# A change to a kernel

A Trainium2 kernel in raw Bass. Each change is traced through the code before it is run; then its result is given, and at the end why.

## The inputs

From the reference program:

~~~python
D_MODEL = 1024
BATCH = 1
SEQ = 512
DEPTH = 2
GLA_HEADS = 4
GLA_DK = 64
GLA_DV = 128
GLA_GATE_RANK = 16
GLA_GATE_TEMP = 16.0
GLA_CHUNK = 64
NSA_HEADS = 8
NSA_KV_GROUPS = 2
NSA_HPG = NSA_HEADS // NSA_KV_GROUPS
NSA_DH = 64
NSA_CMP_BLOCK = 32
NSA_CMP_STRIDE = 16
NSA_CMP_HIDDEN = 128
NSA_SEL_BLOCK = 64
NSA_TOPN = 16
NSA_WINDOW = 512
NSA_QBLOCK = 128
NSA_BRANCHES = 3
SGU_WIDTH = 2 * D_MODEL
SGU_GROUPS = 8
SGU_CHUNK = 128
FFN_HIDDEN = 4 * D_MODEL
NORM_EPS = 1e-6
NEG_BIG = -1e30
POS_BIG = 1e30
EVEN_PROJ_SIZES = (GLA_HEADS * GLA_DK, GLA_HEADS * GLA_DK, GLA_HEADS * GLA_DV, GLA_GATE_RANK, GLA_HEADS * GLA_DV, NSA_HEADS * NSA_DH, NSA_KV_GROUPS * NSA_DH, NSA_KV_GROUPS * NSA_DH, NSA_KV_GROUPS * NSA_DH, NSA_KV_GROUPS * NSA_DH, NSA_KV_GROUPS * NSA_DH, NSA_KV_GROUPS * NSA_DH, NSA_HEADS * NSA_BRANCHES)
EVEN_PROJ_WIDTH = sum(EVEN_PROJ_SIZES)
EVEN_MIX_WIDTH = GLA_HEADS * GLA_DV + NSA_HEADS * NSA_DH
DEPTH_2 = 1
HEAD_DIM = 64
N_HEADS_B = 4
def setup_inputs(seed=0):
    out = dict(first_inputs(seed))
    for name, value in second_inputs(seed + 1).items():
        if name != "x":
            out[name + "_2"] = value
    return out
def setup_inputs(seed=0):
    import zlib
    import numpy as np
    out = dict(_drawn_inputs(seed))
    spreads = {}
    factors = {'nsa_gate_b': 4.701,
     'o_ln_g': 3.8,
     'o_ln_b': 8.0,
     'b_ada_2': 6.216,
     'norm_mix_2': 8.0,
     'norm_ffn_2': 8.0,
     'norm_final_2': 2.781}
    for name, (base, spread) in spreads.items():
        noise = np.random.default_rng([zlib.crc32(name.encode()), seed]).standard_normal(out[name].shape)
        drawn = base * np.exp(spread * noise) if base else spread * noise
        out[name] = jnp.asarray(drawn.astype(out[name].dtype))
    for name, factor in factors.items():
        out[name] = (out[name] * factor).astype(out[name].dtype)
    return out
~~~

## The kernel

This version passes the check below. Parts that the changes do not touch are left out, as marked.

~~~python
from contextlib import ExitStack
import numpy as np
import concourse.bass as bass
from concourse import mybir
F32 = mybir.dt.float32
F32R = mybir.dt.float32r
I32 = mybir.dt.int32
ALU = mybir.AluOpType
ACT = mybir.ActivationFunctionType
AX = mybir.AxisListType
P = 128
SEQ, D = 512, 1024
NT = SEQ // P
# ... lines 14 to 18 left out
GQ, GK, GV, GLR, GR, NQ, KC = 0, 256, 512, 1024, 1040, 1552, 2064
KS, VS, KW, VW, NG = 2320, 2448, 2576, 2704, 2832
GLA_HEADS, CH = 4, 64
RANK = 16
NG_COLS = 24
CMP_N, CMP_STRIDE, CMP_BLOCK = 31, 16, 32
# ... lines 25 to 34 left out
    def link(self, instruction):
        instruction.then_inc(self.semaphore, 1)
        self.n = self.n + 1
        self.engine.wait_ge(self.semaphore, self.n)
    def enter(self, it, links):
        self.base, self.links = self.n, links
        self.n = it * links + self.base
    def leave(self, turns):
        self.n = self.base + turns * self.links
class Stage:
# ... lines 45 to 51 stand in the diff
             ("f1_up0", 6, 2), ("f1_down0", 6, 0), ("f1_up1", 6, 2), ("f1_down1", 6, 0),
             ("f1_up2", 4, 2), ("f1_down2", 4, 0),
             ("s_qk", 8, 2), ("s_v", 4, 2), ("s_small", 1, 1), ("s_upa", 1, 8), ("s_upb", 1, 8),
             ("s_ga", 4, 2), ("s_gb", 4, 2), ("s_out", 4, 0),
             ("g_up0", 12, 2), ("g_down0", 6, 0), ("g_up1", 10, 2), ("g_down1", 5, 0)]
    stages, n, u, done = {}, 0, 0, 0
    for name, count, units in order:
        stages[name] = Stage(n, count, u, done, units or 1)
        n += count
        u += count * units
        done += count * units if units else count + 3
    return stages, n, u
def program(nc, A, out, stop=None):
    S, N_TILES, N_UNITS = plan()
    TWO_PIECES = (S["e_cols"].first + 7, S["e_v"].first + 2, S["e_small"].first)
# ... lines 67 to 80 left out
    with ctx:
# ... lines 82 to 98 left out
        small = sb("small", [P, 64])
# ... lines 100 to 104 left out
        branch_gate = sb("branch_gate", [P, NT, NG_COLS])
# ... lines 106 to 112 left out
        def place(name, shape, at_kb, dt=F32):
            stack = ExitStack()
            if at_kb:
                arena[0] += 1
                stack.enter_context(nc.sbuf_tensor(f"pad{arena[0]}", [P, int(at_kb * KB_)], F32))
            t = stack.enter_context(nc.sbuf_tensor(name, shape, dt))
            stack.close()
            return t
        W_, M_, R_, E_, X_, Y_ = 0, 4, 20, 24, 34, 66
        work = place("work", [P, 2, SEQ], W_)
        m = place("m", [P, NT, D], M_)
# ... lines 124 to 131 left out
        k_s = place("k_s", [P, 2, SEQ], Y_ + 24)
        k_w = place("k_w", [P, 2, SEQ], Y_ + 28)
        x_c = place("x_c", [P, 4, SEQ], Y_ + 32)
# ... lines 135 to 140 stand in the diff
        gla_mask = place("gla_mask", [P, P], Y_ + 59)
        keep = place("keep", [P, SEQ], Y_ + 60)
        cmp_hid = place("cmp_hid", [P, 4, 32], Y_ + 62)
# ... lines 144 to 150 stand in the diff
        state = place("state", [P, 2, 8, P], M_ + 8)
        state_flat = place("state_flat", [P, 2, SEQ], M_ + 8)
        gn_inv = place("gn_inv", [P, 2, SEQ], M_ + 12)
        w_gate = place("w_gate", [P, 256], R_)
        gate_rows = place("gate_rows", [P, NG_COLS], R_ + 1)
        cmp_pos = place("cmp_pos", [P, 2, 16], R_ + 1.25)
# ... lines 157 to 159 left out
        prob = place("prob", [P, 2, 1280], E_)
        prob_n = place("prob_n", [P, 2, 1152], E_)
# ... lines 162 to 166 left out
        w_s = place("w_s", [P, 8, P], E_)
# ... lines 168 to 175 left out
        bias_near = place("bias_near", [P, SLOTS, 256], W_)
# ... lines 177 to 186 left out
        ps = ctx.enter_context(nc.psum_tensor("ps", [P, 8, 512], F32))
        ps_flat = ps[:, :, :].rearrange("p b c -> p (b c)")
        def sem(name):
            return ctx.enter_context(nc.semaphore(name))
        w_loaded = [sem("w_loaded_even"), sem("w_loaded_odd")]
        w_hi_ready, w_lo_ready = sem("w_hi_ready"), sem("w_lo_ready")
# ... lines 193 to 223 stand in the diff
        w_e, w_eo = rows(A["e_w_in"][0]), rows(A["e_w_out"][0])
        w_f1, w_f2 = [rows(A["ffn_w1"][l]) for l in range(2)], [rows(A["ffn_w2"][l]) for l in range(2)]
        w_o, w_oo = rows(A["o_w_in"][0]), rows(A["o_w_out"][0])
# ... lines 227 to 233 left out
        PASSES = ["e_out", "f0_down0", "f0_down1", "f0_down2", "o_out", "f1_down0", "f1_down1",
                  "f1_down2", "s_out", "g_down0", "g_down1"]
        order = ["E", "F0", "O", "F1", "S", "G"]
        last = order.index(stop) if stop else 5
        def runs(phase):
            return order.index(phase) <= last
# ... lines 240 to 280 left out
        def _(sp):
            def load(n, slot, pieces):
                if not isinstance(n, int) or n >= 2:
                    sp.wait_ge(w_lo_ready, n - 1)
                for dst, src in pieces:
                    sp.dma_start(dst, src).then_inc(w_loaded[slot], 16)
# ... lines 287 to 292 left out
            def load_listed(name, w, cols):
                for i, c in enumerate(cols):
                    s = (S[name].first + i) % 2
                    load(S[name].first + i, s, [(by8(w_raw, s), w[:, :, c:c + 256])])
            def load_rows(name, w, first_chunk):
# ... lines 298 to 301 left out
                tiles(sp, st, body)
            def load_pairs(name, w, first_block):
                st = S[name]
                with sp.Fori(0, st.count // 2) as it:
# ... lines 306 to 308 left out
            def row(src):
                sp.dma_start(row_gain[:, :], src.partition_broadcast(P)).then_inc(rows_loaded, 16)
            sp.dma_start(h[:, :, :], A["x"][0].rearrange("(t p) d -> p t d", p=P)).then_inc(x_loaded, 16)
            load_listed("e_cols", w_e, [GQ, GK, GR, GR + 256, NQ, NQ + 256, KC])
            two = [(S["e_cols"].first + 7, KS, KW), (S["e_v"].first + 2, VS, VW)]
            def load_two(n, a, b):
                s = n % 2
                load(n, s, [(by8(w_raw, s)[:, :, 0:P], w_e[:, :, a:a + P]),
                            (by8(w_raw, s)[:, :, P:2 * P], w_e[:, :, b:b + P])])
# ... lines 318 to 331 stand in the diff
            if runs("F0"):
                load_cols("f0_up0", w_f1[0], 0)
            def mlp_loads(l, rows_before, h_before, src):
                load_rows(f"f{l}_down0", w_f2[l], 0)
                sp.wait_ge(h_ready, h_before)
                row(src)
# ... lines 338 to 343 left out
            if runs("O"):
                load_cols("o_u", w_o, 0)
                sp.wait_ge(h_ready, 8)
                sp.dma_start(b_s_row[:, :, :].rearrange("p g t -> p (g t)"),
# ... lines 348 to 350 left out
                sp.wait_ge(y_ready, 16)
# ... lines 352 to 375 left out
            for t in range(NT):
                sp.wait_ge(final_done, t + 1)
                sp.dma_start(out[0].rearrange("(t p) d -> p t d", p=P)[:, t, :],
                             (m if runs("G") else h)[:, t, :]).then_inc(stored, 16)
            sp.wait_ge(stored, 16 * NT)
        @block.gpsimd
        def _(pool):
# ... lines 383 to 395 left out
            nc.gpsimd.memset(ones[:, :], 1.0).then_inc(consts_made, 1)
            n_squares = [0]
            def rstds(count):
                for _ in range(count):
# ... lines 400 to 403 left out
                    chain.link(nc.gpsimd.tensor_scalar(ss[:, c:c + 1], ss[:, c:c + 1], EPS, None, ALU.add))
# ... lines 405 to 407 left out
            chain.link(nc.gpsimd.affine_select(out=gla_mask[:, :], in_=gla_mask[:, :], compare_op=ALU.is_ge, fill=0.0,
                                               base=0, pattern=[[1, P]], channel_multiplier=-1))
            chain.link(nc.gpsimd.affine_select(out=gla_mask[:, CH:P], in_=gla_mask[:, CH:P], compare_op=ALU.is_ge,
# ... lines 411 to 423 stand in the diff
                if cc:
                    pool.wait_ge(ada_mm, cc)
                for k in range(DK):
# ... lines 427 to 432 left out
            def ada_use(k):
# ... lines 434 to 440 left out
                add = nc.gpsimd.tensor_tensor(ada_acc[:, :], ada_acc[:, :], ada_w[:, s, :], ALU.add)
                chain.link(add)
                if k == DK - 1:
                    pool.sem_inc(ada_sum, 1)
            if runs("F0"):
                pool.wait_ge(c_ready, 1)
# ... lines 447 to 449 left out
            if runs("O"):
# ... lines 451 to 454 left out
                last_.then_inc(s_masks, 1)
                for t in range(NT):
                    pool.wait_ge(ln_stat, t + 1)
                    chain.link(nc.gpsimd.tensor_scalar(mv[:, t, 1:2], mv[:, t, 1:2], EPS, None, ALU.add))
                    nc.gpsimd.tensor_tensor(mv[:, t, 1:2], mv[:, t, 1:2], neg_half[:, 0:1],
                                            ALU.pow).then_inc(ln_rstd, 1)
# ... lines 461 to 464 left out
            if runs("S"):
                pool.wait_ge(mm_done, S["s_v"].done)
                nc.gpsimd.iota(dist_i[:, :], pattern=[[-1, SEQ]], base=SEQ - P, channel_multiplier=1)\
                    .then_inc(f_made, 1)
                pool.wait_ge(f_made, 2)
# ... lines 470 to 473 left out
                nc.gpsimd.affine_select(out=far_neg[:, 0, :], in_=far_neg[:, 0, :], compare_op=ALU.is_ge, fill=NEG,
                                        base=DILATED[0][0] - (SEQ - P), pattern=[[1, SEQ]],
                                        channel_multiplier=-1).then_inc(f_made, 1)
# ... lines 477 to 480 left out
        def _(act):
            chain = Chain(act, act_chain)
            def split_hi(n, slot, arrived, used):
                act.wait_ge(w_loaded[slot], arrived)
                if not isinstance(used, int) or used > 0:
                    act.wait_ge(mm_done, used)
                nc.scalar.activation(w_hi[:, slot, :], w_raw[:, slot, :], ACT.Copy).then_inc(w_hi_ready, 1)
            def split_next(st, i, q, it):
                n = st.first + q + 1
                if isinstance(i, int) and st.first + i + 1 >= N_TILES:
                    return
                if isinstance(i, int) and isinstance(it, int):
                    n = st.first + i + 1
                    split_hi(n, n % 2, loaded(n), i * st.per + st.done)
                else:
                    split_hi(i + (st.first + 1), n % 2, it * (loaded(n + 2) - loaded(n)) + loaded(n),
                             i * st.per + st.done)
            def unit_wait(st, i, f, per=2):
                act.wait_ge(mm_done, i * per + (st.done + f + 1))
# ... lines 500 to 509 left out
            def splits(name):
                tiles(act, S[name], lambda i, q, it: split_next(S[name], i, q, it))
# ... lines 512 to 517 left out
            def transposed_hi(p):
                for k in range(DK):
                    if p < 4:
                        act.wait_ge(xt_done, DK * p + k + 1)
                        src, gain = ps[:, k, :], col_gain[:, p, k:k + 1]
                        nc.scalar.activation(x_hi[:, k, :], src, ACT.Copy, scale=gain).then_inc(x_hi_ready, 1)
                    else:
                        act.wait_ge(xt_value, DK * (p - 4) + k + 1)
                        nc.scalar.activation(x_hi[:, k, :], work[:, k % 2, :], ACT.Copy).then_inc(x_hi_ready, 1)
            def bank_pair(t):
                return ps_flat[:, t * 1024:(t + 1) * 1024]
            def post(pass_no, e, partial, h_before, p):
                for t in range(NT):
                    if partial:
                        act.wait_ge(m_added, m_adds[pass_no] + t + 1)
                    else:
                        act.wait_ge(mm_done, sum_done(pass_no, t))
                        chain.link(nc.scalar.activation(m[:, t, :], bank_pair(t), ACT.Copy))
                    square_m(t, e + t, m[:, t, :], bank_pair(t)).then_inc(squares, 1)
                for t in range(NT):
                    act.wait_ge(h_ready, h_before + t + 1)
                    square_m(t, e + NT + t, h[:, t, :], m[:, t, :]).then_inc(squares, 1)
            def copy_sum(pass_no):
                for t in range(NT):
                    act.wait_ge(mm_done, sum_done(pass_no, t))
                    nc.scalar.activation(m[:, t, :], bank_pair(t), ACT.Copy).then_inc(acc_free, 1)
            def cload(dst, src, s=consts_loaded):
                act.dma_start(dst, src, allow_slow_non_contiguous=True).then_inc(s, 16)
# ... lines 546 to 563 left out
            for x in range(2):
                for par in range(2):
                    src = A["nsa_cmp_pos"][0, x].rearrange("(a b) d -> b d a", b=2)
# ... lines 567 to 570 left out
            nc.scalar.activation(small[:, 0:1], h[:, 0, 0:1], ACT.Copy).then_inc(bank_free, 4)
            nc.scalar.activation(small[:, 1:2], h[:, 0, 0:1], ACT.Copy).then_inc(ex_done, 2)
            nc.scalar.activation(small[:, 2:3], h[:, 0, 0:1], ACT.Copy).then_inc(pt_done, 2)
# ... lines 574 to 578 left out
            for i in range(8):
                split_next(st, i, 0, i // 2)
                for f in range(2):
                    u, b_ = 2 * i + f, (st.unit + 2 * i + f) % 4
                    act.wait_ge(mm_done, st.done + u + 1)
                    src = ps[:, b_, :]
                    if u < 2 or 8 <= u < 12:
                        o = nc.scalar.activation(e_t[:, u, :], src, ACT.Copy, scale=HD ** -0.5)
                    elif u < 4:
                        o = nc.scalar.activation(e_t[:, u, :], src, ACT.Copy)
                    elif u < 8:
                        o = nc.scalar.activation(e_t[:, u, :], src, ACT.Silu)
                    elif u < 14:
                        x = u - 12
                        for g in range(2):
                            lo = ps[g * HD:(g + 1) * HD, b_, :]
                            nc.scalar.activation(x_c[0:HD, 2 * x + g, :], lo, ACT.Copy)
                            o = nc.scalar.activation(x_c[HD:P, 2 * x + g, 0:SEQ - 1], lo[:, 1:SEQ], ACT.Copy)
                    else:
                        k_dst = k_s if u == 14 else k_w
                        for g in range(2):
                            for half in range(2):
# ... lines 601 to 614 stand in the diff
            nc.scalar.activation(f_row[0:RANK, :], ps[0:RANK, st.unit % 4, :], ACT.Copy).then_inc(bank_free, 1)
            act.wait_ge(mm_done, st.done + 2)
# ... lines 617 to 638 stand in the diff
                chain.link(nc.scalar.activation(t1[:, b_, :], cum[:, b_, :], ACT.Abs))
# ... lines 640 to 645 stand in the diff
                nc.scalar.activation(t1[:, b_, :], cum[:, b_, :], ACT.Exp).then_inc(gla_exp, 1)
                act.wait_ge(gla_ops, 2 * b_ + 1)
# ... lines 648 to 653 stand in the diff
                nc.scalar.activation(k_end_t[:, v % 2, :], ps[:, 6 + v % 2, 0:P], ACT.Copy).then_inc(gla_ket, 1)
                act.wait_ge(gla_o, v + 1)
                nc.scalar.activation(o_gla[:, 2 * b_:2 * b_ + 2, t * P:(t + 1) * P],
                                     ps[:, 4:6, 0:P],
                                     ACT.Copy).then_inc(gla_oe, 1)
# ... lines 659 to 667 left out
            def exps_nsa(kind, U, su, half, t, it):
                s, nk = su % 2, P * (t + 1)
                st_ = att_stat[:, s, :]
                nc.scalar.activation(prob_n[:, s, 0:CMP_N], small_scores(s, CMP_N), ACT.Exp,
                                     bias=st_[:, 3:4])
                nc.scalar.activation(prob_n[:, s, P:P + nk], ps[:, 2 * s, 0:nk], ACT.Exp,
                                     bias=st_[:, 4:5], accum_out=st_[:, 7:8])
                return nc.scalar.activation(prob_n[:, s, P + nk:P + 2 * nk], ps[:, 2 * s + 1, 0:nk], ACT.Exp,
                                            bias=st_[:, 5:6], accum_out=st_[:, 8:9])
            def exps_dil(kind, U, su, half, t, it):
                s, nk, n0 = su % 2, P * (t + 1), P * min(2, t + 1)
                st_ = att_stat[:, s, :]
                nc.scalar.activation(prob[:, s, 0:n0], small_scores(s, n0), ACT.Exp,
                                     bias=st_[:, 4:5], accum_out=st_[:, 7:8])
                nc.scalar.activation(prob[:, s, n0:n0 + nk], ps[:, 2 * s, 0:nk], ACT.Exp,
                                     bias=st_[:, 4:5], accum_out=st_[:, 8:9])
                return nc.scalar.activation(prob[:, s, n0 + nk:n0 + 2 * nk], ps[:, 2 * s + 1, 0:nk], ACT.Exp,
                                            bias=st_[:, 4:5], accum_out=st_[:, 9:10])
            def exps_fox(kind, U, su, half, t, it):
                s, nk = su % 2, P * (t + 1)
                st_ = att_stat[:, s, :]
                return nc.scalar.activation(prob[:, s, 0:nk], ps[:, 2 * s, 0:nk], ACT.Exp,
                                            bias=st_[:, 4:5], accum_out=st_[:, 7:8])
            def attention(kind, exps):
                order_ = list(kind.turns())
                def body(it):
                    def exp_unit(su):
                        half, t, g0 = order_[su]
                        act.wait_ge(mx_done, it * kind.units + (kind.unit + su + 1))
# ... lines 697 to 699 left out
                    for su, (half, t, g0) in enumerate(order_):
                        n = kind.key_tiles(t)
                        for g in range(groups(n)):
                            width = P * min(4, n - 4 * g)
                            act.wait_ge(tr_done, it * kind.groups + (kind.group + g0 + g + 1))
                            nc.scalar.activation(prob_t[:, (g0 + g) % 2, 0:width], ps[:, 5 + (g0 + g) % 2, 0:width],
                                                 ACT.Copy).then_inc(pt_done, 1)
# ... lines 707 to 712 left out
            def mlp_up(l, part):
                st, base = S[f"f{l}_up{part}"], h2_base(f"f{l}_{part}")
                def turn(i, q, it):
                    split_next(st, i, q, it)
                    for f in range(2):
                        unit_wait(st, i, f)
                        act.wait_ge(h2_ready, i * 2 + (base + f + 1))
                        nc.scalar.activation(work[:, f, :], ps[:, bank(st, q, f), :], ACT.Relu).then_inc(bank_free, 1)
# ... lines 721 to 731 left out
            if runs("F0"):
                nc.scalar.activation(c_col[:, :], c_col[:, :], ACT.Silu).then_inc(c_ready, 1)
                mlp_layer(0, 1, 12)
            if runs("O"):
                act.dma_start(w_s[:, :, :], A["o_w_s"][0].rearrange("g t s -> t g s")).then_inc(sgu_loaded, 16)
                transposed_hi(2)
                for half in range(2):
                    act.wait_ge(ws_mm, half + 1)
                    nc.scalar.activation(w_st[:, 4 * half:4 * half + 4, :].rearrange("p g t -> p (g t)"),
                                         ps[:, 4 + half, :], ACT.Copy).then_inc(ws_copied, 1)
# ... lines 742 to 807 left out
            if runs("G"):
                transposed_hi(5)
                for part in range(2):
                    st, base, up_base = S[f"g_up{part}"], h2_base(f"g_{part}"), 12 * part
                    def turn(i, q, it, st=st, base=base, up_base=up_base):
                        split_next(st, i, q, it)
                        for f in range(2):
                            if q == 0:
                                unit_wait(st, i, f)
                                act.wait_ge(h2_ready, it * 2 + (base + f + 1))
                                nc.scalar.activation(work[:, f, :], ps[:, bank(st, q, f), :],
                                                     ACT.Silu).then_inc(bank_free, 1)
                            else:
                                act.wait_ge(up_ready, it * 2 + (up_base + f + 1))
                                act.sem_inc(bank_free, 1)
# ... lines 823 to 826 left out
                for t in range(NT):
                    act.wait_ge(h_ready, 20 + t + 1)
                    square_m(t, 40 + t, h[:, t, :], m[:, t, :]).then_inc(squares, 1)
        @block.vector
        def _(dve):
            chain = Chain(dve, dve_chain)
            def split_lo(n, slot):
                dve.wait_ge(w_hi_ready, n + 1)
                nc.vector.tensor_tensor(w_lo[:, slot, :], w_raw[:, slot, :], w_hi[:, slot, :].bitcast(F32),
                                        ALU.subtract).then_inc(w_lo_ready, 1)
            def split_next(st, i, q):
                if isinstance(i, int) and st.first + i + 1 >= N_TILES:
                    return
                split_lo(i + (st.first + 1), (st.first + q + 1) % 2)
            def splits(name):
                tiles(dve, S[name], lambda i, q, it: split_next(S[name], i, q))
            def taken(st, i, f, per=2):
                dve.wait_ge(bank_free, i * per + (4 + st.unit + f + 1))
# ... lines 845 to 852 left out
            def transposed_lo(p):
# ... lines 854 to 860 left out
                def value(k):
                    dve.wait_ge(xt_done, DK * p + k + 1)
                    nc.vector.tensor_scalar(work[:, k % 2, :], ps[:, k, :], col_gain[:, p, k:k + 1],
                                            col_bias[:, p - 4, k:k + 1], ALU.mult, ALU.add).then_inc(xt_value, 1)
# ... lines 865 to 873 left out
            def post(pass_no, e, partial, row_no):
                if partial:
                    add_sum(pass_no, False)
                dve.wait_ge(rows_loaded, 16 * row_no)
                for t in range(NT):
# ... lines 879 to 882 left out
                    nc.vector.tensor_tensor(h[:, t, :], h[:, t, :], m[:, t, :], ALU.add).then_inc(h_ready, 1)
                normed(e + NT)
            def add_sum(pass_no, free):
                for t in range(NT):
                    dve.wait_ge(mm_done, sum_done(pass_no, t))
                    add = nc.vector.tensor_tensor(m[:, t, :], m[:, t, :], bank_pair(t), ALU.add)
                    add.then_inc(m_added, 1)
# ... lines 890 to 892 left out
            nc.vector.memset(small[:, 16:17], 0.0).then_inc(h2_ready, 2)
            nc.vector.memset(small[:, 17:18], 0.0).then_inc(gate_used, 2)
            nc.vector.memset(small[:, 18:19], 0.0).then_inc(o_done, 2)
            normed(0)
# ... lines 897 to 903 stand in the diff
            nc.vector.tensor_tensor(branch_gate[:, :, :], branch_gate[:, :, :],
                                    gate_rows[:, :].unsqueeze(1).broadcast_to([P, NT, NG_COLS]),
                                    ALU.add).then_inc(gates_added, 1)
            dve.wait_ge(e_masks, 1)
            for b_ in range(2):
# ... lines 909 to 912 left out
                chain.link(nc.vector.tensor_tensor_scan(cum[:, b_, :], keep[:, :], cum[:, b_, :], 0.0,
                                                        ALU.mult, ALU.add))
                dve.sem_inc(gla_log, 1)
                c3 = cum[:, b_, :].rearrange("p (n c) -> p n c", c=CH)
# ... lines 917 to 928 stand in the diff
                    dve.wait_ge(gla_o, v - 1)
                for j in range(2):
# ... lines 931 to 936 stand in the diff
                b_, t = divmod(v, 4)
                if v + 1 < 8:
                    keep_causal(v + 1)
                dve.wait_ge(gla_ds, v + 1)
                for c in range(2):
                    n = 2 * t + c
                    if n + 1 < 8:
                        chain.link(nc.vector.scalar_tensor_tensor(
                            state[:, b_, n + 1, :], state[:, b_, n, :], chunk_decay[:, b_, n:n + 1],
                            ps[:, 2 + c, 0:P], ALU.mult, ALU.add))
                dve.sem_inc(gla_s, 1)
            def inverse(hd):
# ... lines 949 to 951 left out
                chain.link(nc.vector.tensor_scalar(gn_inv[:, hd % 2, :], ps[:, 6 + hd % 2, :], 1.0 / P, EPS,
                                                   ALU.mult, ALU.add))
# ... lines 954 to 1029 left out
            def attention(kind, maxes, scale, hi, lo, first_block, links):
                order_ = list(kind.turns())
                def body(it):
# ... lines 1033 to 1038 left out
                    def take_out(su):
# ... lines 1040 to 1042 left out
                        src = out_bank(su % 2, half).unsqueeze(1)
# ... lines 1044 to 1228 left out
            if runs("G"):
# ... lines 1230 to 1249 left out
                dve.wait_ge(rows_loaded, 16 * 5)
                for t in range(NT):
                    dve.wait_ge(mm_done, sum_done(10, t))
                    chain.link(nc.vector.tensor_tensor(m[:, t, :], m[:, t, :], bank_pair(t), ALU.add))
                    chain.link(nc.vector.tensor_tensor(m[:, t, :], m[:, t, :], g2_row[:, :], ALU.mult))
                    nc.vector.tensor_tensor(h[:, t, :], h[:, t, :], m[:, t, :], ALU.add).then_inc(h_ready, 1)
# ... lines 1256 to 1260 left out
            else:
                for t in range(NT):
                    dve.wait_ge(h_ready, {"E": 4, "F0": 8, "O": 12, "F1": 16, "S": 20}[stop])
                    nc.vector.memset(small[:, 20 + t:21 + t], 0.0).then_inc(final_done, 1)
        @block.tensor
        def _(pe):
# ... lines 1267 to 1277 left out
            def turned(name, body=None):
                st = S[name]
                def turn(i, q, it):
# ... lines 1281 to 1283 left out
                    for f in range(2):
                        b_ = (st.unit + 2 * q + f) % 4
                        pe.wait_ge(bank_free, i * 2 + (st.unit + f + 1))
# ... lines 1287 to 1290 left out
                        o.then_inc(mm_done, 1)
                tiles(pe, st, turn)
            def straight(name):
                st = S[name]
                def turn(i, q, it):
                    s = (st.first + q) % 2
                    pe.wait_ge(w_lo_ready, i + (st.first + 1))
                    hi, lo = by8(w_hi, s), by8(w_lo, s)
                    for t in range(NT):
                        b_ = (st.unit + 2 * q + t // 2) % 4
                        if t % 2 == 0:
                            pe.wait_ge(bank_free, i * 2 + (st.unit + t // 2 + 1))
                        for k in range(DK):
                            toks = slice(t * P, (t + 1) * P)
                            o = mm3(ps[:, b_, (t % 2) * 256:(t % 2) * 256 + 256], x_hi[:, k, toks], x_lo[:, k, toks],
                                    hi[:, k, :], lo[:, k, :], k == 0, k == DK - 1)
                        if t % 2:
                            o.then_inc(mm_done, 1)
                tiles(pe, st, turn)
            def summed(name, pass_no, a_hi, a_lo, ready=None, base=0):
                st = S[name]
                def turn(i, s, first, last_):
# ... lines 1313 to 1316 left out
                    for t in range(NT):
# ... lines 1318 to 1324 left out
                        if last_ or t == NT - 1:
                            o.then_inc(mm_done, 1)
                for i in range(st.count):
                    turn(i, (st.first + i) % 2, i == 0, i == st.count - 1)
            def all_units(name):
                st = S[name]
                per = 2
                pe.wait_ge(bank_free, 4 + st.unit + st.count * per)
            pe.wait_ge(consts_made, 1)
# ... lines 1334 to 1340 stand in the diff
            pe.wait_ge(bank_free, st.unit + 1)
            hi, lo = by8(w_hi, s), by8(w_lo, s)
            for k in range(DK):
                o = mm3(ps[:, st.unit % 4, :], hi[:, k, 0:P], lo[:, k, 0:P], x_hi[:, k, :], x_lo[:, k, :],
                        k == 0, k == DK - 1)
            o.then_inc(mm_done, 1)
            pe.wait_ge(bank_free, st.unit + 2)
            for t in range(NT):
                toks = slice(t * P, (t + 1) * P)
                for k in range(DK):
# ... lines 1351 to 1374 stand in the diff
                    nc.tensor.matmul(ps[half * HD:(half + 1) * HD, 5, 32 * g:32 * g + CMP_N], cmp_w2[:, 0, :],
                                     cmp_hid[:, g, 0:CMP_N], start=True, stop=True)
            for g in range(2):
                o = nc.tensor.matmul(ps[0:CMP_N, 5, 64 + HD * g:64 + HD * (g + 1)], cmp_hid[:, 2 + g, 0:CMP_N],
# ... lines 1379 to 1385 stand in the diff
                if t == 0:
                    pe.wait_ge(gla_ops, 2 * b_ + 2)
                if v:
# ... lines 1389 to 1397 left out
            for v in range(8):
                b_, t = divmod(v, 4)
# ... lines 1400 to 1658 left out
~~~

## The check

Each version is built for the chip and then run in the instruction-level simulator with its race detector on. The run must end, and the outputs must be finite and agree with the reference within bounds. A version can fail by a data race, a semaphore race, a deadlock, NaN or inf, wrong values, a read of memory that it has not written, or a refusal by the build. The simulator fills memory that was never written with NaN and refuses most reads of bytes that still belong to an earlier tile.

## Change 1, to the kernel above

~~~diff
--- before.py
+++ after.py
@@ -45,7 +45,7 @@
     def __init__(self, first, count, unit, done, per):
         self.first, self.count, self.unit, self.done, self.per = first, count, unit, done, per
 def plan():
-    order = [("e_cols", 8, 2), ("e_v", 3, 2), ("e_small", 1, 2), ("e_out", 4, 0),
+    order = [("e_cols", 8, 2), ("e_small", 1, 2), ("e_v", 3, 2), ("e_out", 4, 0),
              ("f0_up0", 6, 2), ("f0_down0", 6, 0), ("f0_up1", 6, 2), ("f0_down1", 6, 0),
              ("f0_up2", 4, 2), ("f0_down2", 4, 0),
              ("o_u", 8, 2), ("o_v", 8, 2), ("o_out", 8, 0),
@@ -135,6 +135,7 @@
         o_gla = place("o_gla", [P, 4, SEQ], Y_ + 32)
         g_v = place("g_v", [P, NT, 512], Y_ + 40)
         v_sw = place("v_sw", [P, NT, 256], Y_ + 48)
+        cmp_x = place("cmp_x", [P, 2, 8, 2, CMP_N], W_)
         k_end = place("k_end", [P, 2, SEQ], Y_ + 52)
         am = place("am", [P, 2, 2, P], Y_ + 56)
         k_end_t = place("k_end_t", [P, 2, P], Y_ + 58)
@@ -144,7 +145,7 @@
         k_cmp = place("k_cmp", [P, 2, 32], Y_ + 62.5)
         v_cmp = place("v_cmp", [P, 2, HD], Y_ + 62.75)
         cmp_add = place("cmp_add", [P, NT, 32], Y_ + 63.25)
-        cmp_w1 = place("cmp_w1", [P, 2, 16, P], M_)
+        cmp_w1 = [place("cmp_w1_k", [P, 16, P], E_), place("cmp_w1_v", [P, 16, P], M_ + 8)]
         cmp_one = place("cmp_one", [P, NT, 32], Y_ + 59.5)
         cum = place("cum", [P, 2, SEQ], M_)
         t1 = place("t1", [P, 2, SEQ], M_ + 4)
@@ -193,31 +194,28 @@
         mm_done, bank_free = sem("mm_done"), sem("bank_free")
         acc_free, h2_ready = sem("acc_free"), sem("h2_ready")
         x_loaded, consts_loaded = sem("x_loaded"), sem("consts_loaded")
-        e_loaded, s_loaded, rows_loaded, c_loaded = sem("e_loaded"), sem("s_loaded"), sem("rows_loaded"), sem("c_loaded")
+        e_loaded, rows_loaded = sem("e_loaded"), sem("rows_loaded")
         sgu_loaded = sem("sgu_loaded")
         squares, rstd_ready, xs_ready = sem("squares"), sem("rstd_ready"), sem("xs_ready")
         xt_done, x_hi_ready, x_ready, xt_value = sem("xt_done"), sem("x_hi_ready"), sem("x_ready"), sem("xt_value")
         m_added = sem("m_added")
         act_chain, dve_chain, pool_chain = sem("act_chain"), sem("dve_chain"), sem("pool_chain")
-        consts_made, e_evac, e_masks, s_masks = sem("consts_made"), sem("e_evac"), sem("e_masks"), sem("s_masks")
+        consts_made, e_masks, s_masks = sem("consts_made"), sem("e_masks"), sem("s_masks")
         gates_raw, gates_added = sem("gates_raw"), sem("gates_added")
-        cmp_mm, cmp_act, cmp_vec = sem("cmp_mm"), sem("cmp_act"), sem("cmp_vec")
+        cmp_mm, cmp_act = sem("cmp_mm"), sem("cmp_act")
         gla_mm, gla_pre, gla_log, gla_exp, gla_ops = sem("gla_mm"), sem("gla_pre"), sem("gla_log"), sem("gla_exp"), sem("gla_ops")
         gla_a, gla_am, gla_ket, gla_ds, gla_s, gla_o, gla_oe = (sem(x) for x in (
             "gla_a", "gla_am", "gla_ket", "gla_ds", "gla_s", "gla_o", "gla_oe"))
         gn_sq, gn_mm, gn_ms, gn_rs, gn_done = (sem(x) for x in ("gn_sq", "gn_mm", "gn_ms", "gn_rs", "gn_done"))
         sc_done, mx_done, ex_done, pr_done, tr_done, pt_done, pv_done, o_done = (sem(x) for x in (
             "sc_done", "mx_done", "ex_done", "pr_done", "tr_done", "pt_done", "pv_done", "o_done"))
-        e_cmp_done = sem("e_cmp_done")
-        v_ready, ln_stat, ln_rstd, ln_done = sem("v_ready"), sem("ln_stat"), sem("ln_rstd"), sem("ln_done")
+        ln_stat, ln_rstd, ln_done = sem("ln_stat"), sem("ln_rstd"), sem("ln_done")
         ws_mm, ws_copied, mix_mm, mix_evac, y_ready = (sem(x) for x in ("ws_mm", "ws_copied", "mix_mm", "mix_evac", "y_ready"))
-        s_evac, f_made, f_sum, up_ready, gate_ready, mg_ready = (sem(x) for x in (
-            "s_evac", "f_made", "f_sum", "up_ready", "gate_ready", "mg_ready"))
+        f_made, f_sum, up_ready = sem("f_made"), sem("f_sum"), sem("up_ready")
         ada_loaded = [sem("ada_loaded0"), sem("ada_loaded1")]
-        ada_used, ada_sum, ada_mm, ada_mod, ada_cols, c_ready = (sem(x) for x in (
-            "ada_used", "ada_sum", "ada_mm", "ada_mod", "ada_cols", "c_ready"))
-        h_ready, gate_used, y_value, y_hi_ready, cmp_loaded = (sem(x) for x in (
-            "h_ready", "gate_used", "y_value", "y_hi_ready", "cmp_loaded"))
+        ada_sum, ada_mm, ada_mod, c_ready = sem("ada_sum"), sem("ada_mm"), sem("ada_mod"), sem("c_ready")
+        h_ready, gate_used, y_value, y_hi_ready, cmp_loaded, cmp_x_ready, cmp_step = (sem(x) for x in (
+            "h_ready", "gate_used", "y_value", "y_hi_ready", "cmp_loaded", "cmp_x_ready", "cmp_step"))
         final_done, stored = sem("final_done"), sem("stored")
         def rows(w):
             return w.rearrange("(k p) c -> p k c", p=P)
@@ -318,14 +316,14 @@
             load_two(*two[0])
             sp.wait_ge(xt_done, DK)
             for x in range(2):
-                sp.dma_start(cmp_w1[:, x, :, :],
+                sp.dma_start(cmp_w1[x][:, :, :],
                              A["nsa_cmp_w1"][0, x].rearrange("(a q) h -> q a h", q=P)).then_inc(cmp_loaded, 16)
-            load_listed("e_v", w_e, [GV, GV + 256])
-            load_two(*two[1])
             n = S["e_small"].first
             s = n % 2
             load(n, s, [(by8(w_raw, s)[:, :, 0:P], w_e[:, :, GLR:GLR + P]),
                         (by8(w_raw, s)[:, :, P:P + NG_COLS], w_e[:, :, NG:NG + NG_COLS])])
+            load_listed("e_v", w_e, [GV, GV + 256])
+            load_two(*two[1])
             load_rows("e_out", w_eo, 0)
             sp.wait_ge(o_done, 2 + 32)
             row(A["norm_g"][0, 1])
@@ -411,13 +409,14 @@
                                                fill=0.0, base=-CH, pattern=[[0, CH]], channel_multiplier=1))
             nc.gpsimd.memset(am[:, :, :, :], 0.0)
             nc.gpsimd.memset(v_cmp[:, :, :], 0.0)
-            nc.gpsimd.memset(prob_n[:, :, 0:P], 0.0)
             for t in range(NT):
                 for tile_, fill in ((cmp_add, NEG), (cmp_one, 0.0)):
                     nc.gpsimd.affine_select(out=tile_[:, t, :], in_=tile_[:, t, :], compare_op=ALU.is_ge, fill=fill,
                                             base=P * t - (CMP_BLOCK - 1), pattern=[[-CMP_STRIDE, 32]],
                                             channel_multiplier=1)
             nc.gpsimd.memset(keep[:, 0:SEQ:CH], 0.0).then_inc(e_masks, 1)
+            pool.wait_ge(cmp_mm, 1)
+            nc.gpsimd.memset(prob_n[:, :, 0:P], 0.0).then_inc(e_masks, 1)
             rstds(8)
             ada_n = [0, 0]
             def ada_chunk(cc):
@@ -601,14 +600,6 @@
                                 o = nc.scalar.activation(k_dst[half * HD:(half + 1) * HD, g, :],
                                                          ps[g * HD:(g + 1) * HD, b_, :], ACT.Copy)
                     o.then_inc(bank_free, 1)
-            st = S["e_v"]
-            for i in range(3):
-                split_next(st, i, 0, i // 2)
-                for f in range(2):
-                    act.wait_ge(mm_done, st.done + 2 * i + f + 1)
-                    src = ps[:, (st.unit + 2 * i + f) % 4, :].rearrange("p (t c) -> p t c", t=2)
-                    dst = g_v[:, 2 * f:2 * f + 2, 256 * i:256 * i + 256] if i < 2 else v_sw[:, 2 * f:2 * f + 2, :]
-                    nc.scalar.activation(dst, src, ACT.Copy).then_inc(bank_free, 1)
             st = S["e_small"]
             split_next(st, 0, 0, 0)
             act.wait_ge(mm_done, st.done + 1)
@@ -617,22 +608,6 @@
             nc.scalar.activation(branch_gate[:, :, :],
                                  ps[:, (st.unit + 1) % 4, 0:NT * NG_COLS].rearrange("p (t c) -> p t c", t=NT),
                                  ACT.Copy).then_inc(bank_free, 1)
-            act.wait_ge(gates_added, 1)
-            nc.scalar.activation(branch_gate[:, :, :], branch_gate[:, :, :], ACT.Sigmoid).then_inc(gates_raw, 1)
-            act.wait_ge(cmp_mm, 1)
-            chain.link(nc.scalar.activation(small[:, 8:10], ps[:, 4, 0:2], ACT.Copy))
-            for x in range(2):
-                for g in range(2):
-                    c = 2 * x + g
-                    o = nc.scalar.activation(cmp_hid[:, c, 0:CMP_N], ps[:, 4, 32 + 32 * c:32 + 32 * c + CMP_N],
-                                             ACT.Gelu_apprx_tanh, bias=small[:, 8 + x:9 + x])
-            o.then_inc(cmp_act, 1)
-            act.wait_ge(e_masks, 1)
-            act.wait_ge(cmp_mm, 2)
-            nc.scalar.activation(k_cmp[:, :, 0:CMP_N],
-                                 ps[:, 5, 0:64].rearrange("p (g c) -> p g c", g=2)[:, :, 0:CMP_N], ACT.Copy)
-            nc.scalar.activation(v_cmp[0:CMP_N, :, :], ps[0:CMP_N, 5, 64:192].rearrange("p (g c) -> p g c", g=2),
-                                 ACT.Copy).then_inc(cmp_act, 1)
             for b_ in range(2):
                 act.wait_ge(gla_mm, b_ + 1)
                 chain.link(nc.scalar.activation(cum[:, b_, :], ps[:, 6 + b_, :], ACT.Identity, bias=b_gate[:, b_:b_ + 1]))
@@ -640,6 +615,15 @@
                 chain.link(nc.scalar.activation(t1[:, b_, :], t1[:, b_, :], ACT.Exp, scale=-1.0))
                 chain.link(nc.scalar.activation(t1[:, b_, :], t1[:, b_, :], ACT.Ln, bias=1.0))
                 act.sem_inc(gla_pre, 1)
+            def take_v(i):
+                st = S["e_v"]
+                split_next(st, i, 0, i // 2)
+                for f in range(2):
+                    act.wait_ge(mm_done, st.done + 2 * i + f + 1)
+                    src = ps[:, (st.unit + 2 * i + f) % 4, :].rearrange("p (t c) -> p t c", t=2)
+                    dst = g_v[:, 2 * f:2 * f + 2, 256 * i:256 * i + 256] if i < 2 else v_sw[:, 2 * f:2 * f + 2, :]
+                    nc.scalar.activation(dst, src, ACT.Copy).then_inc(bank_free, 1)
+            take_v(0)
             for b_ in range(2):
                 act.wait_ge(gla_log, 2 * b_ + 1)
                 nc.scalar.activation(chunk_decay[:, b_, :], cum[:, b_, CH - 1:SEQ:CH], ACT.Exp)
@@ -648,6 +632,19 @@
                 nc.scalar.activation(t1[:, b_, :], cum[:, b_, :], ACT.Exp, scale=-1.0).then_inc(gla_exp, 1)
                 act.wait_ge(gla_log, 2 * b_ + 2)
                 nc.scalar.activation(k_end[:, b_, :], k_end[:, b_, :], ACT.Exp).then_inc(gla_exp, 1)
+            take_v(1)
+            take_v(2)
+            act.wait_ge(gates_added, 1)
+            nc.scalar.activation(branch_gate[:, :, :], branch_gate[:, :, :], ACT.Sigmoid).then_inc(gates_raw, 1)
+            act.wait_ge(cmp_mm, 1)
+            nc.scalar.activation(cmp_hid[:, :, 0:CMP_N], ps[:, 4, 0:4 * CMP_N].rearrange("p (c n) -> p c n", c=4),
+                                 ACT.Gelu_apprx_tanh).then_inc(cmp_act, 1)
+            act.wait_ge(e_masks, 2)
+            act.wait_ge(cmp_mm, 2)
+            nc.scalar.activation(k_cmp[:, :, 0:CMP_N],
+                                 ps[:, 5, 0:64].rearrange("p (g c) -> p g c", g=2)[:, :, 0:CMP_N], ACT.Copy)
+            nc.scalar.activation(v_cmp[0:CMP_N, :, :], ps[0:CMP_N, 5, 64:192].rearrange("p (g c) -> p g c", g=2),
+                                 ACT.Copy).then_inc(cmp_act, 1)
             for v in range(8):
                 b_, t = divmod(v, 4)
                 act.wait_ge(gla_a, v + 1)
@@ -897,7 +894,6 @@
             split_lo(0, 0)
             transposed_lo(0)
             splits("e_cols")
-            splits("e_v")
             splits("e_small")
             dve.wait_ge(e_loaded, 16 * 10)
             dve.wait_ge(bank_free, 4 + S["e_small"].unit + 2)
@@ -917,12 +913,27 @@
                 chain.link(nc.vector.tensor_tensor(k_end[:, b_, :].rearrange("p (n c) -> p n c", c=CH),
                                                    c3[:, :, CH - 1:CH].broadcast_to([P, 8, CH]), c3, ALU.subtract))
                 dve.sem_inc(gla_log, 1)
+            split_next(S["e_v"], 0, 0)
+            for b_ in range(2):
                 dve.wait_ge(gla_exp, 3 * b_ + 1)
                 nc.vector.tensor_tensor(e_t[:, b_, :], e_t[:, b_, :], t1[:, b_, :], ALU.mult).then_inc(gla_ops, 1)
                 dve.wait_ge(gla_exp, 3 * b_ + 3)
                 chain.link(nc.vector.tensor_tensor(k_end[:, b_, :], k_end[:, b_, :], e_t[:, 2 + b_, :], ALU.mult))
                 nc.vector.tensor_tensor(e_t[:, 2 + b_, :], e_t[:, 2 + b_, :], t1[:, b_, :], ALU.mult)\
                     .then_inc(gla_ops, 1)
+            split_lo(S["e_v"].first + 2, (S["e_v"].first + 2) % 2)
+            split_lo(S["e_v"].first + 3, (S["e_v"].first + 3) % 2)
+            dve.wait_ge(bank_free, 4 + 14)
+            for step in range(4):
+                x, part = divmod(step, 2)
+                if step >= 2:
+                    dve.wait_ge(cmp_step, step - 1)
+                for g in range(2):
+                    src = x_c[:, 2 * x + g, :].rearrange("p (c s) -> p s c", s=CMP_STRIDE)
+                    o = nc.vector.tensor_tensor(
+                        cmp_x[:, step % 2, :, g, :], src[:, 0:CMP_STRIDE:2, part:part + CMP_N],
+                        cmp_pos[:, x, 8 * part:8 * part + 8].unsqueeze(2).broadcast_to([P, 8, CMP_N]), ALU.add)
+                o.then_inc(cmp_x_ready, 1)
             def keep_causal(v):
                 dve.wait_ge(gla_a, v + 1)
                 if v >= 2:
@@ -931,6 +942,7 @@
                     o = nc.vector.copy_predicated(am[:, v % 2, j, :], gla_mask[:, :].bitcast(I32),
                                                   ps[:, j, 0:P])
                 o.then_inc(gla_am, 1)
+            dve.wait_ge(cmp_mm, 1)
             chain.link(nc.vector.memset(state[:, :, 0, :], 0.0))
             keep_causal(0)
             for v in range(8):
@@ -1334,7 +1346,6 @@
             transposes(0, 0)
             pe.wait_ge(x_ready, DK)
             turned("e_cols")
-            straight("e_v")
             st = S["e_small"]
             s = st.first % 2
             pe.wait_ge(w_lo_ready, st.first + 1)
@@ -1351,24 +1362,21 @@
                     o = mm3(ps[:, (st.unit + 1) % 4, t * NG_COLS:(t + 1) * NG_COLS], x_hi[:, k, toks],
                             x_lo[:, k, toks], hi[:, k, P:P + NG_COLS], lo[:, k, P:P + NG_COLS], k == 0, k == DK - 1)
             o.then_inc(mm_done, 1)
-            pe.wait_ge(cmp_loaded, 32)
             pe.wait_ge(e_loaded, 16 * 10)
-            for x in range(2):
-                for a in range(16):
-                    nc.tensor.matmul(ps[:, 4, x:x + 1], cmp_w1[:, x, a, :], cmp_pos[:, x, a:a + 1],
-                                     start=(a == 0), stop=(a == 15))
-            for x in range(2):
-                for g in range(2):
-                    c = 2 * x + g
-                    for a in range(16):
-                        o = nc.tensor.matmul(ps[:, 4, 32 + 32 * c:32 + 32 * c + CMP_N], cmp_w1[:, x, a, :],
-                                             x_c[:, c, 2 * a:2 * a + CMP_STRIDE * (CMP_N - 1) + 1:CMP_STRIDE],
-                                             start=(a == 0), stop=(a == 15))
-            o.then_inc(cmp_mm, 1)
             pe.wait_ge(bank_free, 4 + st.unit + 1)
             for b_ in range(2):
                 nc.tensor.matmul(ps[:, 6 + b_, :], w_gate[0:RANK, b_ * P:(b_ + 1) * P], f_row[0:RANK, :],
                                  start=True, stop=True).then_inc(gla_mm, 1)
+            straight("e_v")
+            pe.wait_ge(cmp_loaded, 32)
+            for step in range(4):
+                x, part = divmod(step, 2)
+                pe.wait_ge(cmp_x_ready, step + 1)
+                for a in range(8):
+                    o = nc.tensor.matmul(ps[:, 4, 2 * CMP_N * x:2 * CMP_N * (x + 1)], cmp_w1[x][:, 8 * part + a, :],
+                                         cmp_x[:, step % 2, a, :, :].rearrange("p g c -> p (g c)"),
+                                         start=(part == 0 and a == 0), stop=(part == 1 and a == 7))
+                o.then_inc(cmp_step if step < 3 else cmp_mm, 1)
             pe.wait_ge(cmp_act, 1)
             for g in range(2):
                 for half in range(2):
@@ -1379,7 +1387,7 @@
                                      cmp_w2[:, 1, :], start=True, stop=True)
             o.then_inc(cmp_mm, 1)
             pe.wait_ge(cmp_act, 2)
-            pe.wait_ge(bank_free, 4 + st.unit + 2)
+            pe.wait_ge(bank_free, 4 + S["e_v"].unit + 6)
             def scores_gla(v):
                 b_, t = divmod(v, 4)
                 toks = slice(t * P, (t + 1) * P)
~~~

### Trace

1. The hunks in order.
- `plan()`: `e_small` moves before `e_v`. This alters tile numbers, units and `mm_done`/`bank_free` counts.
- New `cmp_x` at `W_`.
- `cmp_w1` becomes two tiles, at `E_` and `M_ + 8`.
- Semaphores: eleven names go (`s_loaded`, `c_loaded`, `e_evac`, `cmp_vec`, `e_cmp_done`, `v_ready`, `s_evac`, `gate_ready`, `mg_ready`, `ada_used`, `ada_cols`). `cmp_x_ready` and `cmp_step` come.
- SP: `cmp_w1[x]`, and `e_small` is loaded before `e_v`.
- Pool: the `prob_n` memset goes behind `cmp_mm` 1, with a second `e_masks` increment.
- ACT: `take_v`, the gate sigmoid and the compression block move later. The bias copy into `small[:, 8:10]` goes.
- DVE: splits are explicit, the GLA loop is cut in two, `cmp_x` is built, and a `cmp_mm` wait precedes the `state` memset.
- PE: `straight("e_v")` follows the gate matmul, and compression runs in four steps on bank 4. The final wait changes.

2. Numbers. `e_cols` is tiles 0-7, units 0-15. `e_small` is tile 8, unit 16, done 16. `e_v` is tiles 9-11, units 18-23, done 18. `e_out` still starts at tile 12, unit 24, done 24. `TWO_PIECES` becomes 7, 11, 8. Slot 1 has two such tiles and slot 0 one, as with 7, 10, 11 before, so totals from tile 12 on are equal. The body of `loaded` is left out. It takes the tile number, and its constants follow `S`.

3. Do the SP loads agree? The order is 7, 8, 9, 10, 11, 12. `two[1]` has n = 11, slot 1. Loading tile 9 waits for `w_lo_ready` 8, so tile 7 has been split. Loading tile 10 waits for 9, so tile 8 has been. Each raw slot is free when refilled.

4. Splits on ACT. `e_cols` i=7 gives tile 8 after `mm_done` 14. `e_small` gives tile 9 (slot 1) after 16, when tile 7 is consumed. `take_v(0)` gives tile 10 (slot 0) after 18, when tile 8 is consumed. `take_v(1)` gives 11 after 20, and `take_v(2)` gives 12 after 22. DVE makes lo 8 in `splits("e_cols")`, 9 in `splits("e_small")`, 10 through `split_next`, then 11 and 12. The sequence is complete and in order.

5. Banks. `e_small` uses 0 and 1 after `bank_free` 17 and 18 (units 12, 13 freed: 4+13, 4+14). `e_v` i=0 uses 2 and 3 after 19 and 20. With i=1 it uses 0 and 1 after 21 and 22, the `f_row` and `branch_gate` evacuations. With i=2 it uses 2 and 3 after 23 and 24, the two increments of `take_v(0)`. ACT reads `(18+2i+f)%4`: 2,3; 0,1; 2,3. Equal.

6. Can the three engines lock? PE runs `e_small`, waits for 21, writes banks 6 and 7, then tile 9 with `w_lo_ready` 10, already supplied. ACT drains gates, produces `gla_pre`, then enters `take_v(0)`: hi 10, then `mm_done` 19 and 20. DVE finishes both `gla_log` pairs, then needs hi 10, which ACT issues before any `gla_log` wait. ACT's exp loop then needs `gla_log` 1-4 (present) and `gla_ops` 2b+1, given by DVE after lo 10. DVE's lo 11 needs `take_v(1)`, which follows the exps DVE has consumed. PE tile 11 then runs, and `take_v(2)` issues hi 12 before waiting for `mm_done` 23. Every wait has an earlier source.

7. The split GLA loop: is `t1` overwritten early? ACT writes exp into `t1`, raises `gla_exp` 3b+1, and waits for `gla_ops` 2b+1 before the negative exp. DVE's last use waits for 3b+3. `k_end` is exponentiated after `gla_log` 2b+2. The same order holds for b=0 and 1.

8. `cum` and `t1` lie at `M_`..`M_+8` KB. The old `cmp_w1` covered them, and the removed ACT `cmp_mm` waits protected it. The new V half starts at `M_+8` and is 16·128·4 = 8 KiB, so they are disjoint. The earlier contents of `m` are read by the transposes, which precede `gla_mm` on PE.

9. `state` covers exactly `M_+8`..`M_+16`. Its memset follows `dve.wait_ge(cmp_mm, 1)`, raised by the last matmul of step 3. The Trainium skill's tensor engine page says matmuls start and complete in program order, so all reads of both halves are over.

10. `cmp_w1_k` fills `E_`..`E_+8` KB, under `prob_n`. The `prob_n` memset now waits for `cmp_mm` 1, and ACT waits for `e_masks` 2. DVE's `e_masks` 1 is met by `keep`, since the second increment depends on work behind that DVE wait. Does the Pool wait starve the first norm? The printed `rstds(8)` fits the eight squares of one `post`; the initial four would have to stand in left-out lines 405-407 or nearby. Other tenants of `E_` are also left out. Neither can be turned into a fault here.

11. `cmp_x` is 2·8·2·31·4 = 3968 B, inside the 4 KB of `work`. Later DVE writes follow the `cmp_mm` wait, and later ACT writes follow its own. Source `x_c` was written at units 12 and 13, and `bank_free` 18 covers both. Its alias `o_gla` is written by ACT only after `cmp_mm` 2. `cmp_pos` was awaited by `e_loaded` 160 on DVE.

12. Indices. Element (a, n) of part reads token 16(part+n)+2a, that is 16n+2(8·part+a), matching weight row group 8·part+a and position column 8·part+a. The largest chunk index is 31 of 32. The largest token is 510, so unwritten column 511 of the shifted half stays unread. Adding positions before the product equals the old bias. Output order (x,g,n) gives c=2x+g at 31c, which `"p (c n)"` reads over 124 columns.

13. PSUM bank 4: x=0 is started at part 0, a 0, and closed before x=1 starts. The PSUM page says a start clears bits and not data over the bank, so columns 0-61 survive. The groups are not interleaved.

14. The `cmp_x` ring: DVE step 2 waits for `cmp_step` 1, step 3 for 2. PE raises these after steps 0 and 1. PE waits for `cmp_x_ready` step+1, on the second g write of a strict FIFO engine. No early reuse.

15. Operand rules: the DVE adds are fp32 SBUF, shapes [P,8,31], all starting at partition 0. The matmul takes [128,128] by 62 contiguous columns. Both are legal.

16. The scores wait is 4+18+6 = 28 = 4 initial + 24 units, after the last V copy, so banks 0-3 and `g_v`, `v_sw` are ready. `cmp_act` 2 frees banks 4 and 5; `gla_ops` covers 6 and 7. Removed semaphore names do not occur in printed code; left-out lines cannot be judged.

17. Weighing: no printed line shows a fault. The riskiest new access is the K weight load into `E_` beneath `prob_n`, closed by `pool.wait_ge(cmp_mm, 1)` and, for ACT, `act.wait_ge(e_masks, 2)`. The remaining doubt is any early tenants of `E_` and the Pool order in left-out lines. The forecast is a pass.

Verdict before the run: it passes the check (chance of passing: 86 in 100).

### Result

The version passed the check.

## Why change 1 passed

A near version failed with a data race:

~~~text
RaceCondition: Single-core race (core 0)
WRITE(state) without proper synchronization with prior op READ(cmp_w1_v) which is PE instruction #843, but this WRITE is only synchronized with PE instructions through #842.
Prior Instruction I-7302 :  PE Matmult wait:S[cmp_x_ready]>=3 out=[dt.float32@ps_set+2110:[[4096, 128], [1, 62]]] in=[dt.float32@cmp_x_set:[[992, 128], [1, 62]], dt.float32@cmp_w1_v_set:[[2048, 128], [1, 128]]] start_tensor_calc=True stop_tensor_calc=False tile_size=(128, 128) tile_position=(0, 0) 
Current Instruction I-3455 : DVE Memset out=[dt.float32@state_set:[[2048, 128], [1024, 2], [1, 128]]] mode=Const constant=0  update:S[dve_chain]++1
~~~

From that version to this one:

~~~diff
--- before.py
+++ after.py
@@ -943,4 +943,5 @@
                                                   ps[:, j, 0:P])
                 o.then_inc(gla_am, 1)
+            dve.wait_ge(cmp_mm, 1)
             chain.link(nc.vector.memset(state[:, :, 0, :], 0.0))
             keep_causal(0)
~~~

The easiest place to break was the reuse of `M_ + 8`. `cmp_w1_v` is 16·128·4 = 8192 bytes there, and `state` is 2·8·128·4 = 8192 bytes at the same address.

Before the change, ACT waited for `cmp_mm` 1 and 2 ahead of the `gla_pre` increments, and DVE's `state` memset came after work that depended on them. The change moves those ACT waits behind the exponentials, and PE now reads the weights late. The new `dve.wait_ge(cmp_mm, 1)` restores the order, because the last matmul of step 3 raises `cmp_mm`.

The near version lacked only that line. Its last wait on compression matmuls was `cmp_step` 2, taken for step 3, which covers PE steps 0 and 1. The message agrees: the memset was "only synchronized with PE instructions through #842". Matmul #843 carries `wait:S[cmp_x_ready]>=3` and writes offset 2110 = 4·512 + 62, so it is the first of step 2. It reads `cmp_w1_v`, which the memset overwrites.

The rule, that an overlapping write must be ordered after the earlier read, comes from the message. That the last matmul's increment covers the earlier ones rests on the tensor engine page of the Trainium skill: matmuls start and complete in program order. Behaviour on a chip is not run.

The trace in hindsight. The forecast was right. Step 9 decided it: it named `state` over `M_+8`..`M_+16` and closed it with `dve.wait_ge(cmp_mm, 1)`, the one line missing from the near version. Step 14 has the two `cmp_step` waits that explain why the near version's order stopped at #842. Step 17 ranked the K half under `prob_n` as the riskiest access; the run that failed was over the V half, already closed in step 9.

Steps 2, 10 and 16 leaned on left-out lines: the body of `loaded`, any early tenants of `E_` with the initial `rstds`, and uses of the removed semaphore names. The pass settles those for the simulator only.

To carry over. When a matmul block is moved later in a raw kernel and its weights share bytes with a tile that another engine clears, check that the clearing engine waits for the block's last read, since a ring wait for earlier steps does not cover it.
